# A change to a kernel

A Trainium2 kernel in raw Bass. Each change is traced through the code before it is run; then its result is given, and at the end why.

## The inputs

From the reference program:

~~~python
D_MODEL = 1024
BATCH = 1
SEQ = 1024
DEPTH = 1
DEC_BATCH = 8
DEC_SEQ = 8
PAST_LEN = 1024
PAGE_SIZE = 128
N_HEADS = 16
HEAD_DIM = 64
N_KV_HEADS = 4
GQA_GROUP = N_HEADS // N_KV_HEADS
WINDOW = 128
ATTN_BLOCK = WINDOW
Q_DIM = N_HEADS * HEAD_DIM
KV_DIM = N_KV_HEADS * HEAD_DIM
N_BUCKETS = 32
MAX_EXACT = N_BUCKETS // 2
MAX_DISTANCE = 128
D_CONV = D_MODEL
CONV_WIDTH = 31
N_GROUPS = 4
EXPERTS_PER_GROUP = 8
N_EXPERTS = N_GROUPS * EXPERTS_PER_GROUP
TOP_K = 2
D_EXPERT = 256
MOE_BLOCK = 128
EPS = 1e-6
IN_DIM = 2 * D_CONV + Q_DIM + 2 * KV_DIM + 2 * D_MODEL
SPLITS = [D_CONV, 2 * D_CONV, 2 * D_CONV + Q_DIM, 2 * D_CONV + Q_DIM + KV_DIM,
          2 * D_CONV + Q_DIM + 2 * KV_DIM, 2 * D_CONV + Q_DIM + 2 * KV_DIM + D_MODEL]
kernel_name = "hybrid_conformer_swa_hmoe_step"
_drawn_inputs = setup_inputs
def setup_inputs(seed: int = 0) -> dict:
    key = jax.random.key(seed)
    ks = jax.random.split(key, 28)
    def nrm(k, shape, scale):
        return jax.random.normal(k, shape, jnp.float32) * scale
    return {
        "x_prompt": nrm(ks[0], (BATCH, SEQ, D_MODEL), 1.0),
        "x_sample": nrm(ks[1], (DEC_BATCH, DEC_SEQ, D_MODEL), 1.0),
        "state_conv": nrm(ks[2], (DEC_BATCH, CONV_WIDTH - 1, D_CONV), 0.5),
        "cache_k": nrm(ks[3], (DEC_BATCH, WINDOW, N_KV_HEADS, HEAD_DIM), 1.0),
        "cache_v": nrm(ks[4], (DEC_BATCH, WINDOW, N_KV_HEADS, HEAD_DIM), 1.0),
        "norm_attn_g": 1.0 + nrm(ks[5], (D_MODEL,), 0.05),
        "w_in": nrm(ks[6], (D_MODEL, IN_DIM), D_MODEL ** -0.5),
        "q_norm_g": 1.0 + nrm(ks[7], (HEAD_DIM,), 0.05),
        "k_norm_g": 1.0 + nrm(ks[8], (HEAD_DIM,), 0.05),
        "rel_bias": nrm(ks[9], (N_BUCKETS, N_HEADS), 0.5),
        "attn_sinks": nrm(ks[10], (N_HEADS,), 0.5),
        "w_dw": nrm(ks[11], (CONV_WIDTH, D_CONV), CONV_WIDTH ** -0.5),
        "b_dw": nrm(ks[12], (D_CONV,), 0.02),
        "conv_ln_g": 1.0 + nrm(ks[13], (D_CONV,), 0.05),
        "conv_ln_b": nrm(ks[14], (D_CONV,), 0.02),
        "w_conv_out": nrm(ks[15], (D_CONV, D_MODEL), D_CONV ** -0.5),
        "b_conv_out": nrm(ks[16], (D_MODEL,), 0.02),
        "w_attn_out": nrm(ks[17], (Q_DIM, D_MODEL), Q_DIM ** -0.5),
        "w_out": nrm(ks[18], (D_MODEL, D_MODEL), D_MODEL ** -0.5),
        "norm_ffn_g": 1.0 + nrm(ks[19], (D_MODEL,), 0.05),
        "w_grp": nrm(ks[20], (D_MODEL, N_GROUPS), D_MODEL ** -0.5),
        "b_grp": nrm(ks[21], (N_GROUPS,), 0.01),
        "w_router": nrm(ks[22], (D_MODEL, N_EXPERTS), D_MODEL ** -0.5),
        "b_router": nrm(ks[23], (N_EXPERTS,), 0.01),
        "w_gate": nrm(ks[24], (N_EXPERTS, D_MODEL, D_EXPERT), D_MODEL ** -0.5),
        "w_up": nrm(ks[25], (N_EXPERTS, D_MODEL, D_EXPERT), D_MODEL ** -0.5),
        "w_down": nrm(ks[26], (N_EXPERTS, D_EXPERT, D_MODEL), D_EXPERT ** -0.5),
    }
def setup_inputs(seed=0):
    import zlib
    import numpy as np
    out = dict(_drawn_inputs(seed))
    spreads = {}
    factors = {'q_norm_g': 2.931,
     'attn_sinks': 7.774,
     'conv_ln_b': 3.376,
     'b_grp': 23.667,
     'b_router': 2.704}
    for name, (base, spread) in spreads.items():
        noise = np.random.default_rng([zlib.crc32(name.encode()), seed]).standard_normal(out[name].shape)
        drawn = base * np.exp(spread * noise) if base else spread * noise
        out[name] = jnp.asarray(drawn.astype(out[name].dtype))
    for name, factor in factors.items():
        out[name] = (out[name] * factor).astype(out[name].dtype)
    return out
~~~

## The kernel

This version passes the check below. Parts that the changes do not touch are left out, as marked.

~~~python
from contextlib import ExitStack
import numpy as np
import concourse.bass as bass
from concourse import mybir
F32 = mybir.dt.float32
F16 = mybir.dt.float16
I32 = mybir.dt.int32
U32 = mybir.dt.uint32
ALU = mybir.AluOpType
ACT = mybir.ActivationFunctionType
AX = mybir.AxisListType
ds = bass.ds
P = 128
D = 1024
KC = D // P
# ... lines 16 to 19 left out
TT = NT + 1
TP = TT * P
THIRD = 364
TM = 3 * THIRD
# ... lines 24 to 26 left out
HD, NH, NKV = 64, 16, 4
GQ = NH // NKV
KVW = NKV * HD
QKVW = D + 2 * KVW
# ... lines 31 to 39 left out
COL_A, COL_B, COL_Q, COL_GA, COL_GB = 0, D, 2 * D, 2 * D + QKVW, 3 * D + QKVW
# ... lines 41 to 51 left out
S_X, S_W, S_H = 64.0, 128.0, 32.0
UNSCALE = 1.0 / (S_X * S_W)
class OnChip:
    pass
def mm3(pe, out, stat, mov, start, stop):
    pe.matmul(out, stat[0], mov[0], start=start, stop=False)
    pe.matmul(out, stat[0], mov[1], start=False, stop=False)
    return pe.matmul(out, stat[1], mov[0], start=False, stop=stop)
# ... lines 60 to 63 left out
def attention_phase(nc, sem, g, A):
    with ExitStack() as c:
        def sb(name, shape, dt):
            return c.enter_context(nc.sbuf_tensor(name, shape, dt))
        def ps(name, shape, dt):
            return c.enter_context(nc.psum_tensor(name, shape, dt))
        w_h, w_l = high_weights(g), g.w_qkv_l
# ... lines 71 to 81 left out
        bias = sb("a_bias", [P, NH, 2 * P], F32)
# ... lines 83 to 121 left out
        w_ld = [sem("n_w_ld" + n) for n in "abcd"]
        w_high, w_low, sum_done, mean_done, rstd_done, xg_done, xT_done, x_high, xT_free = (
# ... lines 124 to 141 left out
        block = c.enter_context(nc.Block())
        def slot(buf, t):
            if isinstance(t, int):
                return buf[:, t % 2]
            return buf[:, ds(t % 2, 1)].rearrange("p a n -> p (a n)")
# ... lines 147 to 157 left out
        def _(sp):
# ... lines 159 to 201 left out
        def _(pool):
# ... lines 203 to 246 left out
        def _(act):
# ... lines 248 to 331 left out
            def tile(t, first=False, last=False):
                lo = P if first else 0
# ... lines 334 to 357 left out
        def _(dve):
# ... lines 359 to 476 left out
            def tile(t, first):
                lo = P if first else 0
# ... lines 479 to 514 left out
        def _(pe):
# ... lines 516 to 526 left out
            def early_pieces(t, pair):
                pe.wait_ge(w_low, 2 * pair + 2)
                for nb in range(3):
                    cols = slice(nb * 512, (nb + 1) * 512)
# ... lines 531 to 535 left out
            def half_piece(t, nb, half):
                if half == 0:
                    pe.wait_ge(proj_free, 3 * t + nb)
                cols = slice(nb * 512, (nb + 1) * 512)
# ... lines 540 to 661 left out
def conv_phase(nc, sem, g, A):
    with ExitStack() as c:
        def sb(name, shape, dt):
            return c.enter_context(nc.sbuf_tensor(name, shape, dt))
        W32 = 3
        NP = 5 * KC + 2
        w32, w_h, w_l = g.f_w32, g.f_w_h, g.f_w_l
        gate = g.gate
        gate_b = sb("c_gate_b", [P, TM], F32)
        region = sb("c_region", [P, 5 * TM], F32)
# ... lines 672 to 682 left out
        rstd = region[:, 4 * TM:5 * TM]
        var = gate[:]
        psb = c.enter_context(nc.psum_tensor("c_psb", [P, 3, 512], F32))
        psa = c.enter_context(nc.psum_tensor("c_psa", [P, 3, 512], F32))
        psm = c.enter_context(nc.psum_tensor("c_psm", [P, 2, 512], F32))
# ... lines 688 to 719 left out
        s_sink, s_mm, s_logit, s_stat, s_exp, s_pT_mm, s_pT_high, s_pT_low = (sem("s_" + n) for n in (
            "sink", "mm", "logit", "stat", "exp", "pT_mm", "pT_high", "pT_low"))
        s_pn_mm, s_pn_high, s_pn_low, s_o_mm, s_o_norm, s_oT_mm, s_oT_high, s_oT_low, s_knew_st, s_vnew_st = (
            sem("s_" + n) for n in ("pn_mm", "pn_high", "pn_low", "o_mm", "o_norm", "oT_mm", "oT_high", "oT_low",
                                    "knew_st", "vnew_st"))
        def sample_oT(buf, r):
            rows = slice((r % 2) * HD, (r % 2 + 1) * HD)
            return buf[rows, :, SEQ:SEQ + TS].rearrange("d (a g e) n -> d a g e n", a=2, e=2)[:, :, :, r // 2]
        def sample_oT_ps(r):
            return ps_oT[:, :, r].rearrange("d a (g n) -> d a g n", g=2)
        w_ld, w_high, w_low = sem("c_w_ld"), sem("c_w_high"), sem("c_w_low")
# ... lines 731 to 733 left out
        b_mm, a_mm, ga_mm, ex_mm = sem("c_b"), sem("c_a"), sem("c_ga"), sem("c_ex")
        th_done, a_out, glu_done, glu_free = sem("c_th"), sem("c_aout"), sem("c_glu"), sem("c_glu_free")
        tap_done = sem("c_tap")
        ga_out, ga_st, gb_out, v_out, v_st = (
            sem("c_ga_out"), sem("c_ga_st"), sem("c_gb_out"), sem("c_v_out"), sem("c_v_st"))
        mean_mm, cent, sqd, var_mm, v_done, sq_root, r_done = (
            sem("c_mean"), sem("c_cent"), sem("c_sqd"), sem("c_var"), sem("c_var_out"), sem("c_root"), sem("c_r"))
# ... lines 741 to 746 stand in the diff
            if isinstance(n, int):
                return buf[:, n % 2]
            return buf[:, ds(n % 2, 1)].rearrange("p a n -> p (a n)")
        def slot32(n):
            if isinstance(n, int):
                return w32[:, n % W32]
            return w32[:, ds(n % W32, 1)].rearrange("p a n -> p (a n)")
        def thirds(buf):
            return buf.rearrange("p (s n) -> p s n", s=3)
        def row(buf, k):
            if isinstance(k, int):
                return buf[:, k, :]
            return buf[:, ds(k, 1), :].rearrange("p a n -> p (a n)")
        @block.sync
        def _(sp):
            sp.dma_start(taps[:], A["tapsT"]).then_inc(taps_ld, 16)
            sp.dma_start(vecs[:], A["conv_vecs"]).then_inc(vec_ld, 16)
            sp.dma_start(A["ck_sample"][:, WIN - DSEQ:WIN, :], g.k_s[0:TS, :]).then_inc(s_knew_st, 16)
            sp.dma_start(A["cv_sample"][:, WIN - DSEQ:WIN, :], g.v_s[0:TS, :]).then_inc(s_vnew_st, 16)
            sp.sem_inc(w_ld, 16 * W32)
            with sp.Fori(W32, NP) as n:
# ... lines 768 to 773 stand in the diff
            with pool.Fori(0, KC) as k:
                pool.wait_ge(hist_ld, 16 * k)
                pool.wait_ge(glu_free, k + 1)
                pool.wait_ge(hist_st, 16 * k)
                pool.wait_ge(hist_ps, 16 * k)
                pool.dma_start(glu[:, ds(k % 2, 1), HIST + SEQ:].rearrange("p a (b n) -> p (a b) n", b=NSEQ)[:, :, 0:HIST],
                               A["stateT"][ds(k * P, P)]).then_inc(hist_ld, 16)
                pool.wait_ge(glu_done, 2 * k + 2)
                pool.dma_start(A["sc_prompt"][ds(k * P, P), :],
                               glu[:, ds(k % 2, 1), SEQ:SEQ + HIST].rearrange("p a n -> p (a n)")).then_inc(hist_ps, 16)
                pool.dma_start(A["sc_sample"][ds(k * P, P)],
                               glu[:, ds(k % 2, 1), HIST + SEQ:].rearrange("p a (b n) -> p (a b) n", b=NSEQ)
                               [:, :, DSEQ:]).then_inc(hist_st, 16)
            pool.wait_ge(hist_st, 16 * KC)
# ... lines 788 to 793 stand in the diff
                act.wait_ge(w_ld, 16 * n + 16)
                act.activation(w_h[:, pos], slot32(n).rearrange("p (k m) -> p k m", k=KC), ACT.Copy,
                               scale=S_W).then_inc(w_high, 1)
            def glu_b(k):
                act.wait_ge(b_mm, k + 1)
                act.wait_ge(glu_done, 2 * k)
                act.activation(thirds(th), psb[:, :, 0:THIRD], ACT.Tanh, scale=0.5 * UNSCALE).then_inc(th_done, 1)
            def glu_a(k):
                act.wait_ge(a_mm, k + 1)
                act.activation(thirds(a_s), psa[:, :, 0:THIRD], ACT.Copy, scale=0.5 * UNSCALE).then_inc(a_out, 1)
            def first_taps(k, p):
                act.wait_ge(glu_done, 2 * k + 1)
                act.wait_ge(even_done, k)
                act.sem_inc(taps_go, 1)
                act.activation(row(y, k)[:, 0:SEQ], glu[:, p, 0:SEQ], ACT.Identity,
                               scale=taps[:, ds(k, 1), 0:1].rearrange("p a b -> p (a b)"),
                               bias=vecs[:, 0, ds(k, 1)]).then_inc(even_done, 1)
                act.wait_ge(tap_done, NTAP * k)
                act.sem_inc(taps_go, 1)
                act.activation(y_odd, glu[:, p, 1:1 + SEQ], ACT.Copy,
                               scale=taps[:, ds(k, 1), 1:2].rearrange("p a b -> p (a b)")).then_inc(odd_done, 1)
            def sample_taps(k, p):
                act.wait_ge(glu_done, 2 * k + 2)
                act.sem_inc(taps_go, 1)
                seqs = glu[:, p, HIST + SEQ:].rearrange("p (b n) -> p b n", b=NSEQ)
                for j in range(TAPS):
                    out = prods[:, :, j].rearrange("p (b i) -> p b i", b=NSEQ)
                    tap = taps[:, ds(k, 1), j:j + 1].rearrange("p a b -> p (a b)")
                    if j == 0:
                        act.activation(out, seqs[:, :, 0:DSEQ], ACT.Identity, scale=tap,
                                       bias=vecs[:, 0, ds(k, 1)]).then_inc(prod_done, 1)
                    else:
                        act.activation(out, seqs[:, :, j:j + DSEQ], ACT.Copy, scale=tap).then_inc(prod_done, 1)
            def gate_a_leaves(k):
                act.wait_ge(ga_mm, k + 1)
                act.wait_ge(ga_st, 16 * k)
                act.activation(thirds(gate[:]), psb[:, :, 0:THIRD], ACT.Tanh, scale=0.5 * UNSCALE).then_inc(ga_out, 1)
                act.wait_ge(ga_out, k + 1)
                act.dma_start(A["gates"][ds(k, 1)].rearrange("a p n -> (a p) n"), gate[:]).then_inc(ga_st, 16)
            def gate_b_leaves(i, bank):
                act.wait_ge(ex_mm, 2 * i + 1)
                act.wait_ge(v_st, 16 * i)
                act.activation(thirds(gate_b[:]), bank[:, :, 0:THIRD], ACT.Tanh, scale=0.5 * UNSCALE).then_inc(gb_out, 1)
            def store_v(i):
                act.wait_ge(v_out, i + 1)
                act.dma_start(A["gates"][ds(i + KC, 1)].rearrange("a p n -> (a p) n"), gate_b[:]).then_inc(v_st, 16)
            def sample_operands():
# ... lines 841 to 845 left out
                for a in range(2):
                    act.activation(s_kn_h[a * HD:(a + 1) * HD], ps_k[:, a], ACT.Copy, scale=S_X).then_inc(s_kn_high, 1)
                act.activation(s_kT_h, g.s_kT, ACT.Copy, scale=S_X).then_inc(s_kT_high, 1)
                cut(1, 1)
                act.activation(s_v_h, g.s_v, ACT.Copy, scale=S_X).then_inc(s_v_high, 1)
                for h in range(2):
                    act.activation(s_vn_h[:, h], g.v_s[HS * h:HS * h + HS, :], ACT.Copy, scale=S_X).then_inc(s_vn_high, 1)
# ... lines 853 to 859 left out
            def sample_probs():
                for bank in range(2):
                    act.wait_ge(s_pT_mm, bank + 1)
                    act.activation(s_pT_h[:, 4 * bank:4 * bank + 4], ps_t[:, bank], ACT.Copy, scale=S_X).then_inc(s_pT_high, 1)
            def sample_new_probs():
                for bank in range(2):
                    act.wait_ge(s_pn_mm, bank + 1)
                    act.activation(s_pn_h[:, 4 * bank:4 * bank + 4], ps_n[:, bank], ACT.Copy, scale=S_X).then_inc(s_pn_high, 1)
            def sample_out():
                act.wait_ge(s_oT_mm, 1)
                for r in range(GQ):
                    act.activation(sample_oT(g.oT_h, r), sample_oT_ps(r), ACT.Copy, scale=S_X).then_inc(s_oT_high, 1)
            def chunk(u, p, first=False):
                k = 2 * u + p
                glu_b(k)
                if first:
                    sample_exps()
                    sample_probs()
                glu_a(k)
                if first:
                    sample_new_probs()
                    act.wait_ge(taps_ld, 16)
                    act.wait_ge(vec_ld, 16)
                cut(4 * k + 4, 0)
                cut(4 * k + 5, 1)
                first_taps(k, p)
                if first:
                    sample_out()
                gate_a_leaves(k)
                cut(4 * k + 6, 2)
                sample_taps(k, p)
                if p == 0:
                    gate_b_leaves(u, psa)
                else:
                    act.wait_ge(ex_mm, 2 * u + 2)
                cut(4 * k + 7, 3)
                if p == 1:
                    store_v(u)
# ... lines 898 to 906 left out
            gate_b_leaves(4, psb)
            cut(36, 0)
            act.wait_ge(ex_mm, 10)
            cut(37, 1)
            store_v(4)
# ... lines 912 to 914 left out
            gate_b_leaves(5, psa)
            cut(38, 2)
# ... lines 917 to 919 left out
            act.activation(rstd, var, ACT.Sqrt).then_inc(sq_root, 1)
            act.wait_ge(ex_mm, 12)
            cut(39, 3)
            def swish(k):
                act.wait_ge(z_done, k + 1)
                act.activation(slot(work, k), row(y, k), ACT.Tanh, scale=halves[:, 0, ds(k, 1)],
# ... lines 926 to 946 stand in the diff
            dve.memset(ones[:], 1.0 / D).then_inc(setup, 1)
            dve.sem_inc(w_low, W32 - 1)
            dve.sem_inc(glu_free, 2)
            dve.tensor_scalar(g.s_nsink[:], g.s_nsink[:], -1.0, None, ALU.mult).then_inc(s_sink, 1)
            def low(n, pos):
                dve.wait_ge(w_high, n + 1)
                dve.scalar_tensor_tensor(w_l[:, pos], slot32(n).rearrange("p (k m) -> p k m", k=KC), S_W,
                                         w_h[:, pos], op0=ALU.mult, op1=ALU.subtract).then_inc(w_low, 1)
            def gated(i):
                dve.wait_ge(ex_mm, 2 * i + 2)
                dve.wait_ge(gb_out, i + 1)
                dve.scalar_tensor_tensor(thirds(gate_b[:]), thirds(gate_b[:]), 1.0, psa[:, :, 0:THIRD], op0=ALU.add,
                                         op1=ALU.mult).then_inc(v_out, 1)
            def chunk(k, p):
                dve.wait_ge(th_done, k + 1)
                dve.wait_ge(a_out, k + 1)
                dve.wait_ge(hist_ld, 16 * k + 16)
                dve.scalar_tensor_tensor(glu[:, p, HIST:HIST + SEQ], th[:, 0:SEQ], 1.0, a_s[:, 0:SEQ],
                                         op0=ALU.add, op1=ALU.mult).then_inc(glu_done, 1)
                seqs = glu[:, p, HIST + SEQ:].rearrange("p (b n) -> p b n", b=NSEQ)
                dve.scalar_tensor_tensor(seqs[:, :, HIST:], th[:, SEQ:T].rearrange("p (b i) -> p b i", b=NSEQ), 1.0,
                                         a_s[:, SEQ:T].rearrange("p (b i) -> p b i", b=NSEQ),
                                         op0=ALU.add, op1=ALU.mult).then_inc(glu_done, 1)
            def sample_operands():
                for a in range(2):
                    rows = slice(a * HD, (a + 1) * HD)
                    dve.wait_ge(s_q_high, a + 1)
                    dve.scalar_tensor_tensor(s_qT_l[rows], ps_q[:, a], g.gq64[0:HD, 0:1], s_qT_h[rows],
                                             op0=ALU.mult, op1=ALU.subtract).then_inc(s_q_low, 1)
                dve.wait_ge(s_kn_high, 2)
                for a in range(2):
                    rows = slice(a * HD, (a + 1) * HD)
                    dve.scalar_tensor_tensor(s_kn_l[rows], ps_k[:, a], S_X, s_kn_h[rows],
                                             op0=ALU.mult, op1=ALU.subtract).then_inc(s_kn_low, 1)
                dve.wait_ge(s_kT_high, 1)
                dve.scalar_tensor_tensor(s_kT_l, g.s_kT, S_X, s_kT_h, op0=ALU.mult, op1=ALU.subtract).then_inc(s_kT_low, 1)
                low(1, 1)
                dve.wait_ge(s_v_high, 1)
                dve.scalar_tensor_tensor(s_v_l, g.s_v, S_X, s_v_h, op0=ALU.mult, op1=ALU.subtract).then_inc(s_v_low, 1)
                for h in range(2):
                    dve.wait_ge(s_vn_high, h + 1)
                    dve.scalar_tensor_tensor(s_vn_l[:, h], g.v_s[HS * h:HS * h + HS, :], S_X, s_vn_h[:, h],
                                             op0=ALU.mult, op1=ALU.subtract).then_inc(s_vn_low, 1)
            def sample_softmax():
                for grp in range(NKV):
                    dve.wait_ge(s_mm, grp + 1)
                    dve.scalar_tensor_tensor(s_p[:, 2 * grp:2 * grp + 2], ps_s[:, grp % 2], 1.0 / (S_X * S_X * 8.0),
                                             g.s_bias[:, grp:grp + 1].to_broadcast([P, 2, SW]),
                                             op0=ALU.mult, op1=ALU.add).then_inc(s_logit, 1)
# ... lines 996 to 1004 left out
                dve.tensor_tensor(s_st[:, 2].rearrange("p (g h) -> p g h", h=2),
                                  s_st[:, 1].rearrange("p (g h) -> p g h", h=2), sink_b, ALU.subtract).then_inc(s_stat, 1)
                dve.memset(y[:, :, T:TM], 0.0).then_inc(setup, 1)
# ... lines 1008 to 1010 left out
                dve.tensor_tensor(s_st[:, 5], s_st[:, 3], s_st[:, 4], ALU.add).then_inc(s_stat, 1)
                dve.wait_ge(s_stat, 4)
                dve.reciprocal(s_st[:, 6], s_st[:, 5]).then_inc(s_stat, 1)
            def sample_probs():
                for bank in range(2):
                    dve.wait_ge(s_pT_high, bank + 1)
                    dve.scalar_tensor_tensor(s_pT_l[:, 4 * bank:4 * bank + 4], ps_t[:, bank], S_X,
                                             s_pT_h[:, 4 * bank:4 * bank + 4], op0=ALU.mult,
                                             op1=ALU.subtract).then_inc(s_pT_low, 1)
# ... lines 1020 to 1036 left out
            def conv(k, p, u, first=False):
# ... lines 1038 to 1043 left out
                for j in range(2, TAPS):
# ... lines 1045 to 1048 left out
                    dve.scalar_tensor_tensor(y_j, glu[:, p, j:j + SEQ], tap, y_j, op0=ALU.mult,
                                             op1=ALU.add).then_inc(tap_done, 1)
# ... lines 1051 to 1061 left out
                dve.tensor_reduce(y_s, prods, AX.X, ALU.add).then_inc(tap_done, 1)
                dve.wait_ge(tap_done, NTAP * k + TAPS - 2)
                dve.tensor_tensor(y_p, y_p, y_odd, ALU.add).then_inc(tap_done, 1)
                dve.wait_ge(tap_done, NTAP * k + NTAP)
                dve.sem_inc(glu_free, 1)
# ... lines 1067 to 1091 left out
            gated(4)
            low(37, 1)
            dve.wait_ge(mean_mm, 1)
            for k in range(KC):
                prompt = y[:, k, 0:SEQ].rearrange("p (s n) -> p s n", s=2)
                dve.tensor_tensor(prompt, prompt, psm[:], ALU.subtract).then_inc(cent, 1)
                dve.tensor_tensor(y[:, k, SEQ:TM], y[:, k, SEQ:TM], psb[:, 0, 0:TM - SEQ], ALU.subtract).then_inc(cent, 1)
            low(38, 2)
            dve.wait_ge(var_mm, 1)
            dve.wait_ge(ga_st, 16 * KC)
            dve.tensor_scalar(thirds(var), psb[:, :, 0:THIRD], EPS, None, ALU.add).then_inc(v_done, 1)
            dve.wait_ge(sq_root, 1)
            dve.reciprocal(rstd, rstd).then_inc(r_done, 1)
            dve.wait_ge(r_done, 1)
            dve.tensor_tensor(var, var, rstd, ALU.mult).then_inc(r_done, 1)
            dve.wait_ge(r_done, 2)
            dve.tensor_tensor(var, var, rstd, ALU.mult).then_inc(r_done, 1)
            dve.wait_ge(r_done, 3)
            dve.tensor_scalar(var, var, -0.5, 1.5, ALU.mult, ALU.add).then_inc(r_done, 1)
# ... lines 1111 to 1121 stand in the diff
            def scale(k):
# ... lines 1123 to 1141 stand in the diff
                pe.wait_ge(w_low, n + W32)
                for s in some:
                    cols = slice(s * THIRD, (s + 1) * THIRD)
                    for k in range(KC):
                        last = mm3(pe, out[:, s, 0:THIRD], (w_h[:, pos, k], w_l[:, pos, k]),
                                   (by_col[0][:, k, cols], by_col[1][:, k, cols]), k == 0, k == KC - 1)
# ... lines 1148 to 1150 left out
            def mean(k, first=False, last=False):
                pe.wait_ge(tap_done, NTAP * k + NTAP)
                for n in range(2):
                    done = pe.matmul(psm[:, n], ones[:], row(y, k)[:, n * 512:(n + 1) * 512], start=first, stop=last)
                return done
            def half(j):
                return slice(HD * (j // 2), HD * (j // 2) + HD)
# ... lines 1158 to 1190 left out
            def sample_turn_new():
                for bank in range(2):
                    pe.wait_ge(s_pT_low, bank + 1)
# ... lines 1194 to 1196 left out
            def sample_values():
# ... lines 1198 to 1200 left out
                for u in range(SU):
                    grp, h = u // 2, u % 2
                    cols = slice(grp * HD, (grp + 1) * HD)
# ... lines 1204 to 1232 left out
            def chunk(u, p, first=False):
                k = 2 * u + p
                if p or not first:
                    pe.wait_ge(ga_out, k)
                product(4 * k, 0, psb, b_mm, xn)
                if p:
                    pe.wait_ge(gb_out, u + 1)
                elif not first:
                    pe.wait_ge(v_out, u)
                product(4 * k + 1, 1, psa, a_mm, xn)
                pe.wait_ge(th_done, k + 1)
                product(4 * k + 2, 2, psb, ga_mm, xn)
                pe.wait_ge(a_out, k + 1)
                if first:
                    pe.wait_ge(s_oT_low, GQ)
                product(4 * k + 3, 3, psa, ex_mm, o if p else xn)
                if p or not first:
                    mean(k - 1, first)
# ... lines 1251 to 1259 left out
            pe.wait_ge(gb_out, 5)
            mean(KC - 1, False, True)
            for k in range(KC):
                last = pe.matmul(psb[:, 0, 0:TM - SEQ], ones[:], y[:, k, SEQ:TM], start=k == 0, stop=k == KC - 1)
            last.then_inc(mean_mm, 1)
            pe.wait_ge(v_out, 5)
            product(34, 2, psa, ex_mm, xn)
            pe.wait_ge(cent, 2 * KC)
            for k in range(KC):
                pe.wait_ge(sqd, k + 1)
                for s in range(3):
                    last = pe.matmul(psb[:, s, 0:THIRD], ones[:], sq[:, k, s * THIRD:(s + 1) * THIRD],
                                     start=k == 0, stop=k == KC - 1)
            last.then_inc(var_mm, 1)
            pe.wait_ge(gb_out, 6)
            product(35, 3, psa, ex_mm, o)
            pe.wait_ge(v_done, 1)
            product(36, 0, psb, ex_mm, xn)
            pe.wait_ge(v_out, 6)
            product(37, 1, psa, ex_mm, o)
            pe.wait_ge(gb_out, 7)
# ... lines 1281 to 1420 stand in the diff
            return c.enter_context(nc.sbuf_tensor(name, shape, dt))
        def ps(name, shape, dt):
            return c.enter_context(nc.psum_tensor(name, shape, dt))
        GU = 2 * DE
        HK = KC // 2
        W_GU, W_DN = KC * GU, 2 * D
        wo_h, wo_l = g.wo_h, g.wo_l
# ... lines 1428 to 1469 left out
        rstd = sb("o_rstd", [P, 1], F32)
# ... lines 1471 to 1512 left out
        mm, h_done, sum_done, mean_done, rstd_done, hn_done, hn_st, h_st = (
# ... lines 1514 to 1517 left out
        step, gexp, gexp_out, eexp, eexp_out, both_done, rank_mm, slots_done, toks, scat, ctl_done = (
# ... lines 1519 to 1532 left out
        block = c.enter_context(nc.Block())
# ... lines 1534 to 1537 left out
        def staged(i, v=0):
            if i < 7:
                return ((0, 16), (1, 16), (0, 32), (1, 32), (2, 16), (3, 16), (4, 16))[i]
            f = (i - 7) % 4
            return f, 16 * (v + (i - 7) // 4) + (48 if f < 2 else 32)
# ... lines 1543 to 1550 left out
        def _(sp):
# ... lines 1552 to 1617 left out
        def _(pool):
# ... lines 1619 to 1694 left out
        def _(act):
# ... lines 1696 to 1711 left out
            def cut(load, p, half):
                f, need = load
                act.wait_ge(gu_ld[f][half], need)
                act.activation(gu_h[:, p, halves[half]], gu32[f][:, halves[half]], ACT.Copy,
                               scale=S_W).then_inc(gu_high[half], 1)
# ... lines 1717 to 1723 left out
            def gate(b, p):
# ... lines 1725 to 1786 left out
        def _(dve):
# ... lines 1788 to 1913 left out
            def low(b, load, p, half):
                dve.wait_ge(gu_high[half], b + 1)
                dve.scalar_tensor_tensor(gu_l[:, p, halves[half]], gu32[load[0]][:, halves[half]], S_W,
                                         gu_h[:, p, halves[half]], op0=ALU.mult,
                                         op1=ALU.subtract).then_inc(gu_low[half], 1)
# ... lines 1919 to 1926 left out
            def gate(b, p):
# ... lines 1928 to 2010 left out
        def _(pe):
            def quarter(t, i):
                cols = slice(i // 2 * 512, (i // 2 + 1) * 512)
# ... lines 2014 to 2069 left out
            def down(b, p):
# ... lines 2071 to 2073 left out
                for n in range(2):
                    cols = slice(n * 512, (n + 1) * 512)
# ... lines 2076 to 2126 left out
def program(nc, arrays, debug=None):
    A = dict(arrays)
    A["dist_dram"] = nc.dram_tensor("dist_dram", [COPIES * NH, RW], F32).ap()
    A["gates"] = nc.dram_tensor("gates", [2 * KC, P, TM], F32).ap()
# ... lines 2131 to 2133 left out
    with ExitStack() as c:
        def sb(name, shape, dt, ctx=c):
            return ctx.enter_context(nc.sbuf_tensor(name, shape, dt))
        held = []
        def sem(name):
            held.append(nc.alloc_semaphore(name=name))
            return held[-1]
# ... lines 2141 to 2146 left out
        big = g.big = sb("big", [P, KC * TP], F32)
        g.y = big[:, 0:KC * TM].rearrange("p (k n) -> p k n", k=KC)
        pair = big[:].bitcast(F16).rearrange("p (a k n) -> p a k n", a=2, k=KC)
        g.mT_h, g.mT_l = pair[:, 0], pair[:, 1]
        xnT = g.xnT = sb("xnT", [P, 2, KC, TP], F16)
        g.xnT_h, g.xnT_l = xnT[:, 0], xnT[:, 1]
        wo = xnT[:].rearrange("p a k n -> p a (k n)")[:, :, 0:KC * D].rearrange("p a (k n) -> p a k n", k=KC)
        g.wo_h, g.wo_l = wo[:, 0], wo[:, 1]
        with ExitStack() as c1:
            g.oT_h = sb("oT_h", [P, KC, TP], F16, c1)
            g.oT_l = sb("oT_l", [P, KC, TP], F16, c1)
            g.gate = sb("c_gate", [P, TM], F32, c1)
            g.q_s = g.gate[:, 0:D]
            g.gq64 = sb("gq64", [P, 1], F32, c1)
            g.s_nsink = sb("s_nsink", [P, NKV], F32, c1)
            taken = sb("w_taken", [P, KC * QKVW], F16, c1)
# ... lines 2163 to 2168 stand in the diff
            g.s_kT = cached[:, 0].rearrange("p (m w) -> p m w", w=WIN)
            g.s_v = cached[:, 1].rearrange("p (b n) -> p b n", b=NSEQ)
            g.s_bias = big[:, 2 * KC * 512:2 * KC * 512 + NKV * SW].rearrange("p (g n) -> p g n", g=NKV)
            with ExitStack() as c2:
                g.qkv = sb("qkv", [P, 2, QKVW], F32, c2)
                attention_phase(nc, sem, g, A)
            phase_end()
            g.caT = sb("caT", [P, 2, KC, TM], F16, c1)
# ... lines 2177 to 2183 stand in the diff
        ffn_phase(nc, sem, g, A)
def unused_slots():
    pairs = np.zeros((P * NCOL, 2), np.float32)
    pairs[:, 0] = np.full(P * NCOL, T, np.uint32).view(np.float32)
    return pairs.reshape(P, -1)
def layout(x_prompt, x_sample, state_conv, cache_k, cache_v, norm_attn_g, w_in, q_norm_g, k_norm_g, rel_bias,
           attn_sinks, w_dw, b_dw, conv_ln_g, conv_ln_b, w_conv_out, b_conv_out, w_attn_out, w_out, norm_ffn_g,
           w_grp, b_grp, w_router, b_router, w_gate, w_up, w_down):
    f = np.float32
    x_all = np.zeros((TP, D), f)
# ... lines 2194 to 2199 left out
    gated = np.stack([chunks(w_in[:, COL_GB:COL_GB + D]), chunks(w_attn_out)], 1).reshape(2 * KC, P, KC * P)
    bag = np.stack([chunks(w_in[:, c:c + D]) for c in (COL_B, COL_A, COL_GA)] + [gated[0:KC]], 1)
# ... lines 2202 to 2247 left out
~~~

## The check

Each version is built for the chip and then run in the instruction-level simulator with its race detector on. The run must end, and the outputs must be finite and agree with the reference within bounds. A version can fail by a data race, a semaphore race, a deadlock, NaN or inf, wrong values, a read of memory that it has not written, or a refusal by the build. The simulator fills memory that was never written with NaN and refuses most reads of bytes that still belong to an earlier tile.

## Change 1, to the kernel above

~~~diff
--- before.py
+++ after.py
@@ -741,6 +741,17 @@
         z_done, zt, zi, u_done, hi_done, lo_done = (
             sem("c_z"), sem("c_zt"), sem("c_zi"), sem("c_u"), sem("c_hi"), sem("c_lo"))
         block = c.enter_context(nc.Block())
+        o32 = rstd[:, 0:D]
+        gates = region[:, 0:4 * TM].rearrange("p (a i n) -> p a i n", a=2, i=2)
+        m_bias = sb("m_bias", [P, KC], F32)
+        m_conv = g.f_new[:, 0:2 * THIRD].rearrange("p (a n) -> p a n", a=2)
+        m_u = gate[:, 2 * THIRD:3 * THIRD]
+        m_sum = gate[:, 0:2 * THIRD].rearrange("p (a n) -> p a n", a=2)
+        m_banks = (psm[:, 0, 0:THIRD], psm[:, 1, 0:THIRD], psb[:, 0, 0:THIRD], psb[:, 1, 0:THIRD])
+        m_g_ld, m_g_used, m_b_ld = sem("m_g_ld"), sem("m_g_used"), sem("m_b_ld")
+        m_o_ld, m_o_high, m_o_low = sem("m_o_ld"), sem("m_o_high"), sem("m_o_low")
+        m_mm, m_out, m_u_done, m_done, m_hi, m_lo = (
+            sem("m_mm"), sem("m_out"), sem("m_u"), sem("m_m"), sem("m_hi"), sem("m_lo"))
         NTAP = TAPS
         even_done, odd_done, prod_done, taps_go = sem("c_even"), sem("c_odd"), sem("c_prod"), sem("c_taps_go")
         def slot(buf, n):
@@ -768,6 +779,18 @@
                 sp.wait_ge(w_ld, 16 * n)
                 sp.wait_ge(w_low, n)
                 sp.dma_start(slot32(n), A["w_feat"][ds(n, 1)].rearrange("a p n -> (a p) n")).then_inc(w_ld, 16)
+            sp.dma_start(m_bias[:], A["b_conv_outT"]).then_inc(m_b_ld, 16)
+            for j in range(KC):
+                n = NP + j
+                if n < 6 * KC:
+                    sp.wait_ge(w_ld, 16 * n)
+                    sp.wait_ge(w_low, n)
+                    sp.dma_start(slot32(n), A["w_feat"][n]).then_inc(w_ld, 16)
+                if j:
+                    sp.wait_ge(m_o_low, j)
+                else:
+                    sp.wait_ge(z_done, KC)
+                sp.dma_start(o32, A["w_out"][j * P:(j + 1) * P, :]).then_inc(m_o_ld, 16)
         @block.gpsimd
         def _(pool):
             pool.wait_ge(setup, 1)
@@ -788,6 +811,14 @@
             pool.wait_ge(hist_ps, 16 * KC)
             pool.wait_ge(s_knew_st, 16)
             pool.wait_ge(s_vnew_st, 16)
+            by_chunk = A["gates"].rearrange("(i j) p n -> j p i n", i=2)
+            pool.wait_ge(ga_st, 16 * KC)
+            pool.wait_ge(u_done, KC)
+            for j in range(KC):
+                pool.wait_ge(v_st, 16 * (j + 1))
+                if j > 1:
+                    pool.wait_ge(m_g_used, j - 1)
+                pool.dma_start(gates[:, j % 2], by_chunk[j]).then_inc(m_g_ld, 16)
         @block.scalar
         def _(act):
             def cut(n, pos):
@@ -926,21 +957,53 @@
                                bias=halves[:, 1, ds(k, 1)]).then_inc(zt, 1)
                 act.activation(slot(work2, k), row(y, k), ACT.Identity, scale=vecs[:, 1, ds(k, 1)],
                                bias=vecs[:, 2, ds(k, 1)]).then_inc(zi, 1)
+            def swish_high(k):
                 act.wait_ge(u_done, k + 1)
                 act.activation(row(g.caT_h, k), row(y, k), ACT.Copy, scale=0.5 * S_X).then_inc(hi_done, 1)
-            for k in range(KC):
+            swish(0)
+            swish(1)
+            store_v(5)
+            swish_high(0)
+            swish(2)
+            swish_high(1)
+            gate_b_leaves(6, psb)
+            cut(40, 0)
+            for k in range(3, KC):
                 swish(k)
-                if k == 1:
-                    store_v(5)
-                if k == 2:
-                    gate_b_leaves(6, psb)
-                    cut(40, 0)
-            store_v(6)
-            cut(41, 1)
+                swish_high(k - 1)
+                if k == 5:
+                    store_v(6)
+                    cut(41, 1)
+            swish_high(KC - 1)
             gate_b_leaves(7, psb)
             store_v(7)
-            act.wait_ge(ga_st, 16 * KC)
-            act.wait_ge(v_st, 16 * KC)
+            def merged_out(j, s):
+                n = 3 * j + s
+                act.wait_ge(m_mm, n + 1)
+                act.activation(m_conv[:, n % 2], m_banks[n % 4], ACT.Identity, scale=UNSCALE,
+                               bias=m_bias[:, j:j + 1]).then_inc(m_out, 1)
+            def merged_high(j, s):
+                n = 3 * j + s
+                act.wait_ge(m_done, n + 1)
+                act.activation(g.mT_h[:, j, s * THIRD:(s + 1) * THIRD], m_sum[:, n % 2], ACT.Copy,
+                               scale=0.5 * S_X).then_inc(m_hi, 1)
+            def cut_out(j):
+                act.wait_ge(m_o_ld, 16 * j + 16)
+                act.activation(g.wo_h[:, j], o32, ACT.Copy, scale=S_W).then_inc(m_o_high, 1)
+            act.wait_ge(m_b_ld, 16)
+            act.wait_ge(ex_mm, 16)
+            act.wait_ge(s_knew_st, 16)
+            act.wait_ge(s_vnew_st, 16)
+            for j in range(KC):
+                merged_out(j, 0)
+                if j < KC - 2:
+                    cut(42 + j, (42 + j) % 4)
+                merged_high(j, 0)
+                merged_out(j, 1)
+                cut_out(j)
+                merged_high(j, 1)
+                merged_out(j, 2)
+                merged_high(j, 2)
         @block.vector
         def _(dve):
             dve.memset(glu[:, :, 0:HIST], 0.0).then_inc(setup, 1)
@@ -1111,11 +1174,12 @@
             dve.wait_ge(r_done, 4)
             dve.tensor_tensor(rstd, rstd, var, ALU.mult).then_inc(r_done, 1)
             dve.wait_ge(r_done, 5)
-            def swish_low(k):
+            def swish_sum(k):
                 dve.wait_ge(zi, k + 1)
                 dve.wait_ge(zt, k + 1)
                 dve.scalar_tensor_tensor(row(y, k), slot(work, k), 1.0, slot(work2, k), op0=ALU.add,
                                          op1=ALU.mult).then_inc(u_done, 1)
+            def swish_low(k):
                 dve.wait_ge(hi_done, k + 1)
                 dve.scalar_tensor_tensor(row(g.caT_l, k), row(y, k), 0.5 * S_X, row(g.caT_h, k), op0=ALU.mult,
                                          op1=ALU.subtract).then_inc(lo_done, 1)
@@ -1123,19 +1187,57 @@
                 dve.tensor_tensor(row(y, k), row(y, k), rstd, ALU.mult).then_inc(z_done, 1)
             dve.wait_ge(sqd, KC)
             scale(0)
-            for k in range(1, KC):
-                scale(k)
-                swish_low(k - 1)
-                if k == 1:
-                    gated(5)
+            gated(5)
+            scale(1)
+            for k in range(KC):
+                swish_sum(k)
+                if k < KC - 2:
+                    scale(k + 2)
+                swish_low(k)
+                if k == 0:
                     low(39, 3)
-                if k == 4:
+                if k == 2:
                     low(40, 0)
-                if k == 6:
+                if k == 3:
                     gated(6)
-            swish_low(KC - 1)
-            low(41, 1)
+                if k == 5:
+                    low(41, 1)
             gated(7)
+            dve.wait_ge(lo_done, KC)
+            dve.memset(g.mT_h[:, :, TM:TP], 0.0).then_inc(m_lo, 1)
+            dve.memset(g.mT_l[:, :, TM:TP], 0.0).then_inc(m_lo, 1)
+            def low_out(j):
+                dve.wait_ge(m_o_high, j + 1)
+                dve.scalar_tensor_tensor(g.wo_l[:, j], o32, S_W, g.wo_h[:, j], op0=ALU.mult,
+                                         op1=ALU.subtract).then_inc(m_o_low, 1)
+            def merged_sum(j, s):
+                n = 3 * j + s
+                dve.wait_ge(m_out, n + 1)
+                dve.wait_ge(m_done, n)
+                dve.wait_ge(m_g_ld, 16 * j + 16)
+                dve.scalar_tensor_tensor(m_u, gates[:, j % 2, 0, s * THIRD:(s + 1) * THIRD], 1.0, m_conv[:, n % 2],
+                                         op0=ALU.add, op1=ALU.mult).then_inc(m_u_done, 1)
+                dve.wait_ge(m_u_done, n + 1)
+                dve.scalar_tensor_tensor(m_sum[:, n % 2], gates[:, j % 2, 1, s * THIRD:(s + 1) * THIRD], UNSCALE,
+                                         m_u, op0=ALU.mult, op1=ALU.add).then_inc(m_done, 1)
+            def merged_low(j, s):
+                n = 3 * j + s
+                dve.wait_ge(m_hi, n + 1)
+                dve.scalar_tensor_tensor(g.mT_l[:, j, s * THIRD:(s + 1) * THIRD], m_sum[:, n % 2], 0.5 * S_X,
+                                         g.mT_h[:, j, s * THIRD:(s + 1) * THIRD], op0=ALU.mult,
+                                         op1=ALU.subtract).then_inc(m_lo, 1)
+            for j in range(KC):
+                merged_sum(j, 0)
+                if j < KC - 2:
+                    low(42 + j, (42 + j) % 4)
+                merged_low(j, 0)
+                merged_sum(j, 1)
+                low_out(j)
+                merged_low(j, 1)
+                merged_sum(j, 2)
+                dve.wait_ge(m_done, 3 * j + 3)
+                dve.sem_inc(m_g_used, 1)
+                merged_low(j, 2)
         @block.tensor
         def _(pe):
             def product(n, pos, out, done, by_col, some=(0, 1, 2)):
@@ -1281,140 +1383,25 @@
             product(38, 2, psb, ex_mm, xn)
             pe.wait_ge(v_out, 7)
             product(39, 3, psa, ex_mm, o)
-def merge_phase(nc, sem, g, A):
-    with ExitStack() as c:
-        def sb(name, shape, dt):
-            return c.enter_context(nc.sbuf_tensor(name, shape, dt))
-        w32, w_h, w_l = g.f_w32, g.f_w_h, g.f_w_l
-        o32 = sb("m_o32", [P, D], F32)
-        bias = sb("m_bias", [P, KC], F32)
-        conv = sb("m_conv", [P, 2, THIRD], F32)
-        gates = sb("m_gates", [P, 2, 2, TM], F32)
-        u = sb("m_u", [P, 2, THIRD], F32)
-        m = g.gate[:, 0:2 * THIRD].rearrange("p (a n) -> p a n", a=2)
-        psum = c.enter_context(nc.psum_tensor("m_ps", [P, 4, 512], F32))
-        g_ld, g_used = sem("m_g_ld"), sem("m_g_used")
-        w_ld, w_high, w_low, b_ld = sem("m_w_ld"), sem("m_w_high"), sem("m_w_low"), sem("m_b_ld")
-        w_free = sem("m_w_free")
-        o_ld, o_high, o_low = sem("m_o_ld"), sem("m_o_high"), sem("m_o_low")
-        mm, out_a, u_done, m_done, hi, lo = (
-            sem("m_mm"), sem("m_out"), sem("m_u"), sem("m_m"), sem("m_hi"), sem("m_lo"))
-        block = c.enter_context(nc.Block())
-        def slot(buf, n):
-            if isinstance(n, int):
-                return buf[:, n % 2]
-            return buf[:, ds(n % 2, 1)].rearrange("p a n -> p (a n)")
-        def bank(n):
-            return psum[:, ds(n % 4, 1), 0:THIRD].rearrange("p a n -> p (a n)")
-        def gate_cols(j, i, s):
-            return gates[:, ds(j % 2, 1), i, s * THIRD:(s + 1) * THIRD].rearrange("p a n -> p (a n)")
-        def cols(buf, k, s):
-            return buf[:, ds(k, 1), ds(s * THIRD, THIRD)].rearrange("p a n -> p (a n)")
-        @block.sync
-        def _(sp):
-            sp.dma_start(bias[:], A["b_conv_outT"]).then_inc(b_ld, 16)
+            def merged(j, s):
+                n = 3 * j + s
+                pos = (40 + j) % 4
+                if s == 0:
+                    pe.wait_ge(w_low, 40 + j + W32)
+                if n in (2, 3):
+                    pe.wait_ge(gb_out, 8)
+                if n > 3:
+                    pe.wait_ge(m_out, n - 3)
+                cols = slice(s * THIRD, (s + 1) * THIRD)
+                for k in range(KC):
+                    if n == 0:
+                        pe.wait_ge(lo_done, k + 1)
+                    last = mm3(pe, m_banks[n % 4], (w_h[:, pos, k], w_l[:, pos, k]),
+                               (g.caT_h[:, k, cols], g.caT_l[:, k, cols]), k == 0, k == KC - 1)
+                last.then_inc(m_mm, 1)
             for j in range(KC):
-                if j < KC - 2:
-                    if j:
-                        sp.wait_ge(w_ld, 16 * j)
-                    sp.wait_ge(w_low, j + 2)
-                    sp.dma_start(w32[:, (j + 42) % 3], A["w_feat"][j + 42]).then_inc(w_ld, 16)
-                if j:
-                    sp.wait_ge(o_low, j)
-                sp.dma_start(o32[:], A["w_out"][j * P:(j + 1) * P, :]).then_inc(o_ld, 16)
-        @block.gpsimd
-        def _(pool):
-            by_chunk = A["gates"].rearrange("(i j) p n -> j p i n", i=2)
-            with pool.Fori(0, KC) as j:
-                pool.wait_ge(g_ld, 16 * j)
-                pool.wait_ge(g_used, j + 1)
-                pool.dma_start(gates[:, ds(j % 2, 1)].rearrange("p a i n -> p (a i) n"),
-                               by_chunk[ds(j, 1)].rearrange("a p i n -> (a p) i n")).then_inc(g_ld, 16)
-        def weights(buf, n):
-            return buf[:, ds(n % 4, 1)].rearrange("p a k m -> p (a k) m")
-        def staged(n):
-            return w32[:, ds((n + 40) % 3, 1)].rearrange("p a (k m) -> p (a k) m", k=KC)
-        @block.scalar
-        def _(act):
-            act.sem_inc(out_a, 3)
-            act.wait_ge(b_ld, 16)
-            def cut(j):
-                act.wait_ge(w_ld, 16 * j + 16)
-                act.wait_ge(w_free, j)
-                act.activation(weights(w_h, j + 2), staged(j + 2), ACT.Copy, scale=S_W).then_inc(w_high, 1)
-            def cut_out(j):
-                act.wait_ge(o_ld, 16 * j + 16)
-                act.activation(g.wo_h[:, ds(j, 1), :].rearrange("p a n -> p (a n)"), o32[:], ACT.Copy,
-                               scale=S_W).then_inc(o_high, 1)
-            def step(j, s):
-                n = 3 * j + s
-                act.wait_ge(mm, n + 1)
-                act.activation(slot(conv, n), bank(n), ACT.Identity, scale=UNSCALE,
-                               bias=bias[:, ds(j, 1)]).then_inc(out_a, 1)
-                act.wait_ge(m_done, n + 1)
-                act.activation(cols(g.mT_h, j, s), slot(m, n), ACT.Copy, scale=0.5 * S_X).then_inc(hi, 1)
-            with act.Fori(0, KC - 2) as j:
-                cut(j)
-                cut_out(j)
                 for s in range(3):
-                    step(j, s)
-            with act.Fori(KC - 2, KC) as j:
-                cut_out(j)
-                for s in range(3):
-                    step(j, s)
-        @block.vector
-        def _(dve):
-            dve.memset(g.mT_h[:, :, TM:TP], 0.0).then_inc(lo, 1)
-            dve.memset(g.mT_l[:, :, TM:TP], 0.0).then_inc(lo, 1)
-            dve.sem_inc(g_used, 2)
-            dve.sem_inc(w_low, 2)
-            dve.sem_inc(w_free, 2)
-            def low(j):
-                dve.wait_ge(w_high, j + 1)
-                dve.scalar_tensor_tensor(weights(w_l, j + 2), staged(j + 2), S_W, weights(w_h, j + 2), op0=ALU.mult,
-                                         op1=ALU.subtract).then_inc(w_low, 1)
-            def low_out(j):
-                dve.wait_ge(o_high, j + 1)
-                dve.scalar_tensor_tensor(g.wo_l[:, ds(j, 1), :].rearrange("p a n -> p (a n)"), o32[:], S_W,
-                                         g.wo_h[:, ds(j, 1), :].rearrange("p a n -> p (a n)"), op0=ALU.mult,
-                                         op1=ALU.subtract).then_inc(o_low, 1)
-            def step(j, s):
-                n = 3 * j + s
-                dve.wait_ge(out_a, n + 4)
-                dve.wait_ge(g_ld, 16 * j + 16)
-                dve.scalar_tensor_tensor(slot(u, n), gate_cols(j, 0, s), 1.0, slot(conv, n), op0=ALU.add,
-                                         op1=ALU.mult).then_inc(u_done, 1)
-                dve.wait_ge(u_done, n + 1)
-                dve.scalar_tensor_tensor(slot(m, n), gate_cols(j, 1, s), UNSCALE, slot(u, n), op0=ALU.mult,
-                                         op1=ALU.add).then_inc(m_done, 1)
-                dve.wait_ge(hi, n + 1)
-                dve.scalar_tensor_tensor(cols(g.mT_l, j, s), slot(m, n), 0.5 * S_X, cols(g.mT_h, j, s),
-                                         op0=ALU.mult, op1=ALU.subtract).then_inc(lo, 1)
-            def chunk(j):
-                low_out(j)
-                for s in range(3):
-                    step(j, s)
-                dve.wait_ge(m_done, 3 * j + 3)
-                dve.sem_inc(g_used, 1)
-            with dve.Fori(0, KC - 2) as j:
-                low(j)
-                chunk(j)
-            with dve.Fori(KC - 2, KC) as j:
-                chunk(j)
-        @block.tensor
-        def _(pe):
-            with pe.Fori(0, KC) as j:
-                with pe.Fori(0, 3) as s:
-                    pe.wait_ge(w_low, j + 1)
-                    n = 3 * j + s
-                    pe.wait_ge(out_a, n)
-                    for k in range(KC):
-                        last = mm3(pe, bank(n), (weights(w_h, j)[:, k], weights(w_l, j)[:, k]),
-                                   (g.caT_h[:, k, ds(s * THIRD, THIRD)], g.caT_l[:, k, ds(s * THIRD, THIRD)]),
-                                   k == 0, k == KC - 1)
-                    last.then_inc(mm, 1)
-                pe.wait_ge(mm, 3 * j + 3)
-                pe.sem_inc(w_free, 1)
+                    merged(j, s)
 def ffn_phase(nc, sem, g, A):
     with ExitStack() as c:
         def sb(name, shape, dt):
@@ -2163,6 +2150,7 @@
             g.w_qkv_l = taken[:].rearrange("p (k n) -> p k n", k=KC)
             g.f_w32 = taken[:, 0:6 * D].bitcast(F32).rearrange("p (a n) -> p a n", a=3)
             g.f_w_h = taken[:, 6 * D:6 * D + 4 * D].rearrange("p (a k m) -> p a k m", a=4, k=KC)
+            g.f_new = taken[:, 10 * D:12 * D].bitcast(F32)
             new = taken[:, 10 * D:10 * D + 4 * KVW].bitcast(F32).rearrange("p (a n) -> p a n", a=2)
             g.k_s, g.v_s = new[:, 0], new[:, 1]
             cached = big[:, 0:2 * NSEQ * KVW].rearrange("p (a n) -> p a n", a=2)
@@ -2177,7 +2165,6 @@
             g.caT_h, g.caT_l = g.caT[:, 0], g.caT[:, 1]
             g.f_w_l = sb("f_w_l", [P, 4, KC, P], F16, c1)
             conv_phase(nc, sem, g, A)
-            merge_phase(nc, sem, g, A)
             if debug:
                 debug(nc, sem, g, A)
         phase_end()
~~~

### Trace

1. Hunks in order.
- Names: `o32` (columns 4TM on of `region`), `gates` (columns 0 to 4TM), `m_conv` on `g.f_new`, `m_u` and `m_sum` on `gate`, `m_banks` on `psm` and `psb`, new semaphores.
- SP: bias load, weight loads 42 to 47, eight `o32` loads.
- Pool: eight `gates` loads counted on `m_g_ld`.
- ACT: swish reordered, merge steps and `cut_out` added.
- DVE: swish split and reordered, merge steps added.
- PE: `merged(j, s)`; the old `merge_phase` is deleted.
- Program: `g.f_new` added, the call removed.

2. Shapes. `taken` holds 8*1536 = 12288 = 12*D halves, so 10D:12D gives 1024 fp32, and `m_conv` needs 728. `o32` takes 1024 of TM = 1092. `gates` is [P,2,2,1092], and `gates[:, j % 2]` matches `by_chunk[j]` as [P,2,TM]. Each `m_banks` entry is 364 fp32 in one bank. SBUF gains only `m_bias`, 32 bytes per partition.

3. Old contents of the aliased buffers.
- `m_conv` covers `k_s`/`v_s`. ACT waits `s_knew_st` and `s_vnew_st` at 16, so the two stores have finished reading, and the sample products lie behind `ex_mm` 16.
- `o32` covers `rstd`. SP's `sp.wait_ge(z_done, KC)` is met only after all eight `scale` reads.
- `gates` covers part of `region`, whose layout is left out. The visible late users `work` and `work2` are read by `swish_sum`, and `pool.wait_ge(u_done, KC)` closes those.
- `m_u`/`m_sum` cover `var`, whose last read precedes `scale(0)`.
- `mT_h`/`mT_l` cover `y`. DVE waits `lo_done` 8, which implies every `hi_done`. PE takes the same `lo_done` waits before `m_mm` 1, so ACT's first `mT_h` write is later too.
- `wo_h` covers `xnT`. The last `xn` product is 38, behind ACT's `ex_mm` 16.

4. Weight ring. Load n overwrites slot n-3; low(m) leaves `w_low` at m+3, so `sp.wait_ge(w_low, n)` is exact. `cut(40,0)` replaces 36, and `gate_b_leaves(6)` waits `ex_mm` 13, which is product 36. `cut(41,1)` replaces 37: `store_v(6)` needs `v_out` 7, and `gated(6)` waits `ex_mm` 14. `cut(42+j)` replaces 38+j: 38 and 39 lie behind `ex_mm` 16, and for j=2 piece 40 ends at `m_mm` 3 while `merged_out(2,0)` waits 7. j=5 replaces 43, done at `m_mm` 12, with a wait for 16. All hold.

5. Could the swish order deadlock? ACT: swish 0, swish 1, `store_v(5)`. DVE: scale 0, `gated(5)` (`ex_mm` 12, `gb_out` 6, both available earlier), scale 1, sum 0, scale 2, low 0. ACT then passes `swish_high(0)` and swish 2. At k=2 DVE waits `hi_done` 3; ACT reaches `swish_high(2)` after `gate_b_leaves(6)` (product 36, gated by `v_done`) and `cut(40)` (load 40 needs low(37), done). At k=5 DVE waits `hi_done` 6; ACT first does `store_v(6)`, fed by `gated(6)` at k=3, then `cut(41)` from load 41, then swish 6 (`z_done` 7, given at DVE k=4). `gated(7)` needs product 39, which needs `v_out` 7 and low(39). No cycle. Work slot 0 is rewritten by swish 2 after `swish_high(0)` waited `u_done` 1; later trips keep that distance.

6. PSUM. `psm` was last read by DVE's centering, and PE waited `cent` 16. n=2,3 use `psb`, guarded by `gb_out` 8, ACT's read of product 38. n=4 waits `m_out` 1, n=23 waits 20, each the read of n-4. `gated(7)` reads `psa`, not a merge bank. PE, ACT and DVE stay apart by bank or wait.

7. Merge steps. n=0: ACT writes `m_conv[0]`, DVE waits `m_out` 1, writes `m_u`, waits `m_u_done` 1, writes `m_sum[0]`; ACT waits `m_done` 1, DVE waits `m_hi` 1. The single `m_u` is covered by `dve.wait_ge(m_done, n)`. At n=2, `m_conv[0]` is rewritten after ACT waited `m_done` 1, and `m_sum[0]` after DVE waited `m_hi` 1 in `merged_low` 0. n=23 is alike. On SP, load 43 precedes the wait on `m_o_low` 1, and load 44 needs, besides load 43's completion, only `m_o_low` 1 and low(41), so `cut(44)` is fed. `o32` reloads wait `m_o_low` j, which follows load j-1's consumption, so one `m_o_ld` transfer is in flight at a time.

8. Pool's loads: does each `m_g_ld` threshold have one meaning? The deleted loop had `pool.wait_ge(g_ld, 16 * j)` ahead of each load. The new loop has `pool.wait_ge(v_st, 16 * (j + 1))` and, for j > 1, `pool.wait_ge(m_g_used, j - 1)`. Trip 0 issues the load into slot 0. Trip 1 needs `v_st` 32, passed long before since `gate_b_leaves(2)` waited for it, so load 1 is issued at once into slot 1. Both add 16 to `m_g_ld`, and nothing waits for load 0.

9. DVE's `merged_sum(0,0)` does `dve.wait_ge(m_g_ld, 16)` and reads `gates[:, 0]`. Increments from load 0 and load 1 can both meet that 16. The Trainium skill's DMA page says the SDMA engines finish independently, each posting its own +1, that a shared queue does not order two transfers, and that two DMAs in flight on one semaphore let such a wait pass before the first has landed. Could another wait hide this? DVE's `m_out` and `m_done` waits come from ACT and DVE, not from these transfers. `v_st` orders the DRAM source only.

10. Later trips. Load 2 waits `m_g_used` 1, so load 0's threshold was passed, but load 1 may still be moving; `m_g_ld` 32 for j=1 may then be filled by loads 1 and 2. The same pairing runs to load 7, whose wait for 128 is complete. So the flaw recurs for j = 0 to 6. The DRAM side is sound: `ga_st` 128 and the chained `v_st` order the `A["gates"]` reads.

11. Weighing. Deadlock, space, banks and aliases close on printed lines. What remains is `m_g_ld`: two unordered transfers increment it while DVE waits for 16 and reads `gates[:, 0]`. The issue of both loads is unconditional, so a checker of semaphores should meet it at the first gate load; stale gate data is a consequence possible only on some timings. The forecast is a semaphore race, with remaining doubt over whether the detector treats one queue's transfers as ordered.

Verdict before the run: it fails with a semaphore race (chance of passing: 17 in 100).

### Result

The version failed with a semaphore race.

~~~text
SemaphoreRace: DVE (I-4675) waits for semaphore $166 m_g_ld >= 16, which can be met by Pool (I-2590) (incremented it to 16) and also by Pool (I-2592) (incremented it to 32): on hardware the wait may pass after either.
~~~

## Trying a fix

Steps 8 and 9 found this fault: Pool's I-2590 and I-2592 are loads 0 and 1, taking `m_g_ld` to 16 and 32 against DVE's wait for 16. Step 10 extends it. A repair must order each load after the previous one's count; the deleted loop's wait does.

~~~diff
--- before.py
+++ after.py
@@ -817,4 +817,5 @@
             for j in range(KC):
                 pool.wait_ge(v_st, 16 * (j + 1))
+                pool.wait_ge(m_g_ld, 16 * j)
                 if j > 1:
                     pool.wait_ge(m_g_used, j - 1)
~~~

Load j now starts after `m_g_ld` reaches 16 * j, so its increments follow those that DVE's wait for chunk j - 1 counted, and each threshold has one meaning. Load 1 may still run beside chunk 0's arithmetic. No cycle arises, because a load's completion needs nothing from DVE. The remaining risk is a second fault that the first report hid, most likely in the left-out layout of `region`; the other printed counters appear sound. Chance of passing: 88 in 100.

The patched version passed the check.

The pass confirms that `pool.wait_ge(m_g_ld, 16 * j)` cures the fault: load j starts only after the count that DVE's wait for chunk j - 1 needs. It gives up having two `gates` loads in flight, though load j + 1 can still run beside chunk j's arithmetic. The order that the try says a repair must have is not the only one: a semaphore per slot, with DVE's threshold counted per slot, or an order that puts each load after DVE's wait for the load before it, would also do. The patched version was not run on a chip.

## Why change 1 failed

The rule that decides the case is in the Trainium skill's DMA page: a DMA's engines finish independently, each adding 1 to the semaphore, so a later DMA's early completions can fill an earlier one's count. Where a wait counts a DMA's increment, an increment outside its count is safe only when ordered after the wait or after the increments counted. The deleted loop's `pool.wait_ge(g_ld, 16 * j)` gave the second order.

A chip could compute with stale data: the page reports stale partitions on trn2 from two in-flight DMAs on one semaphore. Whether `gates` would come back stale here was not tested.

The trace in hindsight. Steps 8 and 9 decided it, with "nothing waits for load 0", that is, nothing on Pool before load 1 is issued. Recounted: `low(m)` leaves `w_low` at 2 + m + 1 = m + 3; product 36 brings `ex_mm` to 13 and product 39 to 16; n = 23 waits `m_out` 20, the read of n = 19; `v_st` 32 is the wait of `gate_b_leaves(2)`; step 10's range of j = 0 to 6 holds. Step 3 on `work` and `work2` rested partly on the left-out layout of `region`. The result settles step 11's doubt: the detector does not order these two transfers by their queue. The patched version's pass agrees with the trace's closings on deadlock, space, banks and aliases.

To carry over. When a load loop is rewritten, check whether the wait on the load's own semaphore was dropped; if two DMAs can then be in flight on one semaphore, a threshold for the first no longer identifies it.
